# A change to a kernel

A Trainium2 kernel in raw Bass. Each change is traced through the code before it is run; then its result is given, and at the end why.

## The inputs

From the reference program:

~~~python
D_MODEL = 1024
BATCH = 1
SEQ = 512
DEPTH = 1
N_Q_HEADS = 16
N_KV_HEADS = 2
HEAD_DIM = 64
Q_GROUP = N_Q_HEADS // N_KV_HEADS
WINDOW = 128
BLOCK = 128
ATTN_W = N_Q_HEADS * HEAD_DIM
KV_W = N_KV_HEADS * HEAD_DIM
N_BUCKETS = 32
MAX_DISTANCE = 128
LRU_W = D_MODEL
LRU_BLOCKS = 8
LRU_BW = LRU_W // LRU_BLOCKS
CONV_W = 4
LRU_C = 8.0
N_EXPERTS = 16
N_GROUPS = 4
EXPERTS_PER_GROUP = N_EXPERTS // N_GROUPS
TOP_K = 2
EXPERT_FF = 512
ALPHA = (2 * DEPTH) ** 0.25
BETA = (8 * DEPTH) ** -0.25
LN_EPS = 1e-5
IN_SPLITS = (ATTN_W, KV_W, KV_W, LRU_W, LRU_W, D_MODEL, D_MODEL)
IN_W = sum(IN_SPLITS)
kernel_name = "hybrid_swa_rglru_grouped_moe_deepnorm_adaln"
~~~

The reference program's inputs, by name, type and shape:

~~~text
x: float32 [1, 512, 1024]
c: float32 [1, 1024]
ada_w: float32 [1, 1024, 6144]
ada_b: float32 [1, 6144]
w_in: float32 [1, 1024, 5376]
attn_sink: float32 [1, 16]
rel_bias: float32 [32, 16]
conv_w: float32 [1, 4, 1024]
conv_b: float32 [1, 1024]
lru_wa: float32 [1, 8, 128, 128]
lru_ba: float32 [1, 1024]
lru_wx: float32 [1, 8, 128, 128]
lru_bx: float32 [1, 1024]
lru_lambda: float32 [1, 1024]
w_out: float32 [1, 1024, 1024]
ln1_g: float32 [1, 1024]
ln1_b: float32 [1, 1024]
router_w: float32 [1024, 16]
router_b: float32 [16]
moe_w_gate: float32 [1, 16, 1024, 512]
moe_w_up: float32 [1, 16, 1024, 512]
moe_w_down: float32 [1, 16, 512, 1024]
ln2_g: float32 [1, 1024]
ln2_b: float32 [1, 1024]
~~~

## The kernel

This version passes the check below. Parts that the changes do not touch are left out, as marked.

~~~python
import math
from contextlib import ExitStack
import numpy as np
import concourse.bass as bass
from concourse import mybir
ALU = mybir.AluOpType
ACT = mybir.ActivationFunctionType
AX = mybir.AxisListType
F32 = mybir.dt.float32
F32R = mybir.dt.float32r
I32 = mybir.dt.int32
U32 = mybir.dt.uint32
P = 128
D = 1024
KT = D // P
T = 512
NT = T // P
NQ, HD = 16, 64
WIN = 128
NBUCKET, MAXDIST = 32, 128
NE, GRP, EPG = 16, 4, 4
FF = 512
FT = FF // P
ALPHA = 2 ** 0.25
EPS = 1e-5
LRU_C = 8.0
MASKED = -1e30
COL_Q, COL_K, COL_V, COL_LX = 0, 1024, 1152, 1280
COL_LG, COL_GA, COL_GB = 2304, 3328, 4352
TILES = ([("k", 0, COL_K), ("v", 0, COL_V)]
         + [("lx", i, COL_LX + P * i) for i in range(KT)]
         + [("q", i, COL_Q + P * i) for i in range(KT)]
         + [("lg", i, COL_LG + P * i) for i in range(KT)]
         + [("gb", i, COL_GB + P * i) for i in range(KT)]
         + [("ga", i, COL_GA + P * i) for i in range(KT)])
NPROJ = len(TILES)
AT = {(kind, i): s for s, (kind, i, _) in enumerate(TILES)}
NSLOT = NPROJ + 1
SPLITS = ([[s + 2] for s in range(39)] + [[41, 42], [43, 44], [45, 46], [47, 48], [49]])
NU = 16
START = [13 + (3 * n) // 2 for n in range(NU)]
UNIT_AT = {s: n for n, s in enumerate(START)}
NA2 = 16
A2_BUFS = 3
A2_AT = [2 + n // 2 for n in range(NA2 // 2)]
A2_BUF = [n % 3 for n in range(NA2 // 2)] + [2, 0, 1, 0, 1, 0, 2, 0]
A2_ROUND = [A2_BUF[:n].count(b) for n, b in enumerate(A2_BUF)]
A2_DVE = [4 + m for m in range(8)]
A2_SUM = [9, 12]
SUB = 32
NOVER = 31
NBLK = NE + NOVER
TCOL = NBLK + 5
NSLOTS = 3
C_ID, C_LOW, C_HOT, C_TOK, C_EXP, C_LT, C_GT, C_COLG, C_SEL, C_END = 0, 128, 256, 640, 644, 660, 676, 692, 693, 709
C_IOTA, C_ROW, C_FLIP = C_END, C_END + 64, C_END + 64 + P
FIRST, MORE, LAST, NUM = 0, NE, 2 * NE, 3 * NE
def constants():
    c = np.zeros((P, C_END + 64 + 2 * P), np.float32)
    c[:, C_ID:C_ID + P] = np.eye(P)
    c[:, C_LOW:C_LOW + P] = np.triu(np.ones((P, P)), 1)
    dist = np.arange(383) - 127
    exact = NBUCKET // 2
    d = np.maximum(dist, 0)
    df = np.maximum(d, 1).astype(np.float32)
    large = exact + (np.log(df / exact) / math.log(MAXDIST / exact) * (NBUCKET - exact)).astype(np.int32)
    bucket = np.where(d < exact, d, np.minimum(large, NBUCKET - 1))
    for j in range(383):
        if 0 <= dist[j] < WIN:
            c[bucket[j], C_HOT + j] = 1.0
        else:
            c[NBUCKET, C_HOT + j] = MASKED
    c[NBUCKET, C_HOT + 383] = MASKED
# ... lines 74 to 83 left out
def hybrid_layer(nc, x, c, ada_w, ada_b, w_in, attn_sink, rel_bias, conv_w, conv_b, lru_wa, lru_ba,
                 lru_wx, lru_bx, lru_lambda, w_out, ln1_g, ln1_b, router_w, router_b, moe_w_gate,
                 moe_w_up, moe_w_down, ln2_g, ln2_b, consts, out):
    def dram(name, shape, dt=F32):
        return nc.dram_tensor(name, shape, dt, kind="Internal").ap()
# ... lines 89 to 93 left out
    with ctx:
        base = 16512
        top = [base]
        def region(nbytes):
            at = top[0]
            top[0] += nbytes
            assert top[0] <= 229344, top[0]
            return at
        def at(offset, name, shape, dt=F32):
            size = 4 * int(np.prod(shape[1:]))
            assert offset + size <= 229344, name
            return nc.alloc_sbuf_tensor_at(name, shape, dt, offset=offset), offset + size
        KB = 1024
        R_S = region(5 * KB + 768)
        R_A = region(16 * KB)
        R_B = region(16 * KB)
        R_W = region(36 * KB)
        R_Q = region(16 * KB)
        R_U = region(32 * KB)
        R_Y = region(16 * KB)
        R_Z = region(32 * KB)
        R_T = region(38 * KB)
        def small(name, shape, dt=F32):
            t, end = at(small.at, name, shape, dt)
            small.at = (end + 31) // 32 * 32
            assert small.at <= R_A
            return t
        small.at = R_S
        cst = small("cst", [P, C_END])
        ident = cst[:, C_ID:C_ID + P]
        ones = small("ones", [P, P])
        pcol = small("pcol", [P, 64])
        k8 = small("k8", [P, KT])
# ... lines 127 to 199 left out
        assert o <= R_T + 8 * KB
        ada2 = [at(R_Z + 8 * KB * i, f"ada2_{i}", [P, 2 * D])[0] for i in range(A2_BUFS)]
        adab2, _ = at(R_Z + 24 * KB, "adab2", [P, 2, 512])
        mod2row, _ = at(R_Z + 28 * KB, "mod2row", [P, 2, 512])
        ln1row, _ = at(R_T + 12 * KB, "ln1row", [P, 2, 512])
        zrow, _ = at(R_Z, "zrow", [P, D])
# ... lines 206 to 217 left out
        def route(name, shape, dt=F32):
            t, route.at = at(route.at, name, shape, dt)
            route.at = (route.at + 31) // 32 * 32
            return t
# ... lines 222 to 284 left out
        psum = ctx.enter_context(nc.psum_tensor("psum", [P, 8, 512], F32))
        bank = [psum[:, i, :] for i in range(8)]
        scores = psum[:, 2:4, :].rearrange("p a (b s) -> p a b s", b=2)
        ptps = psum[:, 4:6, :].rearrange("p a (b h q) -> p a b h q", b=2, h=2)
        XB = (1, 2, 3, 5)
        def sem(name):
            return ctx.enter_context(nc.semaphore(name))
# ... lines 292 to 309 left out
        names = """setup_done pcol_ps bvec_ps xT_ps u_even u_odd mod1_ps mod1_sb u_hi u_lo split_hi split_lo proj_ps evac
            pcol_sb exp_small dve_order c_done bvec_sb conv_done lr_ps li_ps er_done ti_done
            ix_done ta_done m2_done sqrt_done h_done sc_ps mod1_row logit_done exp_done pt_ps pt_sb o_ps pn_done
            ya_done sq_done g_arg g_tanh gelu_done yb_done y_done y_hi y_lo ada2_used ada2_acc
            mod2_raw mod2_row wout_ps ln_sqrt_in ln_sqrt x1_done u2_done u2T_ps u2T_sb part_ps part_sb logits_ps
            rt_exp_in rt_exp m_done pos_ps ctrl_done pool_went pe_went y_zero z_done idx_ready onehots idx_ps slotw wcol_ps
            fin_z fin_s fin_sqrt xT_m_ps xgs_rdy xs_rdy gu_ps silu_done h_done_m
            hT_ps hT_sb d_ps y_ev fin_n fin_out v_ps v_sb idn_done pool_in t_done""".split()
        S = {n: sem(n) for n in names}
# ... lines 319 to 326 left out
        def load_gate_up(sp, e, slot, half):
            ks = slice(4 * half, 4 * half + 4)
            for m, v in enumerate((wg_v, wu_v)):
                sp.dma_start(wgu[slot][m][:, ks, :], v[e][:, ks, :]).then_inc(gu_in[slot][half], 16)
        def load_down(sp, e, slot):
            for half in range(2):
                sp.dma_start(wdn[slot][:, 2 * half:2 * half + 2, :], wd_v[e][:, half, :, :]).then_inc(dn_in[slot], 16)
        @block.sync
        def _(sp):
# ... lines 336 to 340 left out
            def load_tile(t):
                if t >= 3:
                    sp.wait_ge(S["split_lo"], t - 2)
                if t < NPROJ:
                    col = TILES[t][2]
                    sp.dma_start(raw[t % 3][:, :].rearrange("p (k n) -> p k n", k=KT),
                                 w_in_v[:, :, col:col + P]).then_inc(raw_in[t % 3], 16)
                else:
                    k = t - NPROJ
                    sp.dma_start(raw[t % 3][:, :], w_out[0, k * P:(k + 1) * P, :]).then_inc(raw_in[t % 3], 16)
            for t in range(3):
                load_tile(t)
            sp.wait_ge(S["bvec_sb"], 1)
            sp.dma_start(bias_vec_d, bvec[:, :]).then_inc(bias_dma, 16)
            sp.wait_ge(bias_dma, 16)
            def load_bias(hg):
                if hg >= 2:
                    sp.wait_ge(S["logit_done"], 4 * (hg - 1))
                for par in range(2):
                    src = bass.AP(bias_vec_d.tensor, (4 * hg + par) * 384, [[1, P], [2 * 384, 2], [1, 256]])
                    sp.dma_start(bias[hg % 2][:, par, :, :], src).then_inc(bias_in[hg % 2], 16)
            sp.wait_ge(S["mod1_ps"], 8)
            sp.dma_start(wax[:, 0, :, :], lru_wa[0].rearrange("h i j -> i h j")).then_inc(lruw_in, 16)
            sp.dma_start(wax[:, 1, :, :], lru_wx[0].rearrange("h i j -> i h j")).then_inc(lruw_in, 16)
            for t in range(3, NPROJ + KT):
                load_tile(t)
                if t == 10:
                    load_bias(0)
                if t == START[4] - 3:
                    sp.wait_ge(S["mod2_row"], 2)
                    load_bias(1)
                if t == START[8] - 1:
                    load_bias(2)
                if t == START[12] - 1:
                    load_bias(3)
                if t == 17:
                    for h in range(2):
                        sp.wait_ge(S["mod2_row"], h + 1)
                        for g in range(4):
                            sp.dma_start(mod_d[h, g:g + 1, :], mod2row[32 * g:32 * g + 1, h, :]).then_inc(mod2_out, 16)
            sp.wait_ge(mod2_out, 16 * 8)
            mod_flat = mod_d.rearrange("h g n -> (h g n)")
            def row_of(i):
                return mod_flat[i * D:(i + 1) * D].partition_broadcast(P)
            sp.wait_ge(S["proj_ps"], NPROJ - 2)
            sp.dma_start(gate1r[:, :], row_of(0)).then_inc(rows_in, 16)
            sp.dma_start(a2r[:, :], row_of(3)).then_inc(rows_in, 16)
            sp.wait_ge(S["proj_ps"], NPROJ - 1)
            sp.dma_start(b2r[:, :], row_of(1)).then_inc(rows_in, 16)
            sp.wait_ge(S["proj_ps"], NPROJ)
            for t in range(NT):
                sp.dma_start(x1[:, t, :], x[0, t * P:(t + 1) * P, :]).then_inc(x1_in, 16)
            sp.wait_ge(S["y_lo"], KT)
            load_gate_up(sp, 0, 0, 0)
            load_gate_up(sp, 0, 0, 1)
            load_down(sp, 0, 0)
            sp.wait_ge(S["wout_ps"], 2 * NT)
            sp.dma_start(iota[:, :], consts[:, C_IOTA:C_IOTA + 64 + P]).then_inc(iota_in, 16)
            for g in range(4):
                sp.dma_start(gate2c[32 * g:32 * g + 32, :],
# ... lines 401 to 416 left out
            sp.dma_start(be2r[:, :], ln2_b[0].partition_broadcast(P)).then_inc(rows_in, 16)
            def refill(e, slot, last):
                sp.wait_ge(S["gu_ps"], last + 1)
                load_gate_up(sp, e, slot, 0)
                load_gate_up(sp, e, slot, 1)
                sp.wait_ge(S["d_ps"], last + 1)
                load_down(sp, e, slot)
            with sp.Fori(1, 5) as trip:
                for slot in range(NSLOTS):
                    last = sp.value_load(ctrl[0:1, bass.ds(3 * trip + (LAST + slot - 3), 1)], min_val=0, max_val=NBLK - 1)
                    refill(3 * trip + slot, slot, last)
            last = sp.value_load(ctrl[0:1, LAST + 12:LAST + 13], min_val=0, max_val=NBLK - 1)
            refill(15, 0, last)
            for t in range(NT):
                sp.wait_ge(S["fin_out"], t + 1)
# ... lines 432 to 434 left out
        def _(pool):
# ... lines 436 to 438 left out
            pool.dma_start(flip[:, :], consts[:, C_FLIP:C_FLIP + P]).then_inc(flip_in, 16)
            for n in range(NA2):
                j, half = (n // 2, n % 2) if n < 8 else (4 + n % 4, (n - 8) // 4)
                if n == A2_BUFS:
                    for h in range(2):
# ... lines 444 to 454 left out
                if 3 <= n < 11:
                    pool.wait_ge(S["ada2_used"], n - 2)
                if n == 11:
                    pool.wait_ge(S["ada2_acc"], 2)
# ... lines 459 to 462 left out
                if n == 14:
                    pool.wait_ge(S["ada2_used"], 9)
                if n == 15:
                    pool.wait_ge(S["ada2_acc"], 6)
                pool.dma_start(ada2[A2_BUF[n]][:, :], ada_v[:, j, (2 + 2 * half) * D:(4 + 2 * half) * D])\
                    .then_inc(ada2_sem[A2_BUF[n]], 16)
            pool.wait_ge(S["ada2_used"], 10)
            pool.memset(zrow[:, :], 0.0).then_inc(S["z_done"], 1)
            pool.wait_ge(S["z_done"], 1)
# ... lines 472 to 479 left out
            def gather(par):
                pool.indirect_dma_start(xring[par][:, :], None, u2_g,
                                        bass.IndirectOffsetOnAxis(ap=idn[par][:, 0:1], axis=0)).then_inc(gath[par], 16)
# ... lines 483 to 503 left out
            for t in range(NT):
                at_row = [bass.IndirectOffsetOnAxis(ap=yrow[:, r, t:t + 1], axis=0) for r in range(2)]
                if t == 0:
                    pool.indirect_dma_start(fin[t][1][:, :], None, y_d, at_row[0]).then_inc(fgather[t], 16)
                else:
                    pool.indirect_dma_start(x1[:, t, :], None, y_d, at_row[0], compute_op=ALU.add).then_inc(fgather[t], 16)
                pool.indirect_dma_start(fin[t][2][:, :], None, y_d, at_row[1]).then_inc(fgather[t], 16)
        @block.scalar
        def _(act):
            A = act.activation
# ... lines 514 to 533 left out
            def split(t):
                act.wait_ge(raw_in[t % 3], 16 * (t // 3 + 1))
                if t < NPROJ:
# ... lines 537 to 539 left out
                    A(whi[t % 3][:, :, :], raw[t % 3][:, :].rearrange("p (k n) -> p k n", k=KT), ACT.Copy)\
                        .then_inc(S["split_hi"], 1)
                else:
                    k = t - NPROJ
                    act.wait_ge(mod2_out, 16 * 8)
# ... lines 545 to 550 left out
            for k in range(KT):
                bias_, scale_ = mod1[:, k:k + 1], mod1[:, 8 + k:9 + k]
                if k % 2 == 1:
                    act.wait_ge(S["u_odd"], k // 2 + 1)
                    A(uh[:, k, :], uT[:, k, :], ACT.Copy).then_inc(S["u_hi"], 1)
                else:
                    act.wait_ge(S["xT_ps"], k + 1)
                    A(uh[:, k, :], bank[XB[k % 4]], ACT.Identity, bias=bias_, scale=scale_).then_inc(S["u_hi"], 1)
# ... lines 559 to 562 left out
            def evacuate(s):
# ... lines 564 to 581 left out
                elif kind == "gb":
# ... lines 583 to 585 left out
                    A(gt[i % 2][:, :], b, ACT.Tanh, scale=0.5).then_inc(S["evac"], 1)
                else:
                    act.wait_ge(S["yb_done"], min(KT, KT - 1 + i))
                    if i >= 2:
                        act.wait_ge(S["y_done"], i - 1)
                    A(gt[i % 2][:, :], b, ACT.Tanh, scale=0.5).then_inc(S["evac"], 1)
            for s in range(NPROJ + 2):
# ... lines 593 to 595 left out
                if n is not None:
# ... lines 597 to 599 left out
                    if n % 4 == 0:
                        A(ptb[:, :, :, 0, :], ptps[:, :, :, 0, :], ACT.Copy).then_inc(S["pt_sb"], 1)
                    else:
                        A(ptb[:, :, :, :, :], ptps[:, :, :, :, :], ACT.Copy).then_inc(S["pt_sb"], 1)
                i = s - 5
# ... lines 605 to 610 left out
                if 0 <= i < KT:
                    act.wait_ge(S["li_ps"], i + 1)
                    A(ix[:, i, :], bank[7], ACT.Sigmoid, bias=pcol[:, 48 + i:49 + i]).then_inc(S["ti_done"], 1)
                    act.wait_ge(S["er_done"], i + 1)
                    A(yb[:, i, :], dec[:, i, :], ACT.Tanh, scale=k8[:, i:i + 1]).then_inc(S["t_done"], 1)
# ... lines 616 to 622 left out
                if s in (6, 8):
                    h = 1 if s == 6 else 0
                    act.wait_ge(S["v_ps"], 5 - h)
                    A(kk[h][:, :], bank[4 + h], ACT.Copy).then_inc(S["v_sb"], 1)
# ... lines 627 to 645 left out
                if n is not None:
                    act.wait_ge(S["logit_done"], n + 1)
                    hi = P if n % 4 == 0 else 256
                    for a in range(2):
                        for b in range(2):
# ... lines 651 to 658 left out
            def ln_sqrt(t):
                act.wait_ge(S["ln_sqrt_in"], t + 1)
                A(rstd[:, t:t + 1], aggr[:, t, 1:2], ACT.Sqrt, bias=epst[:, 0:1]).then_inc(S["ln_sqrt"], 1)
            def store_u2(t):
                act.wait_ge(S["u2_done"], t + 1)
                act.dma_start(u2_d[t * P:(t + 1) * P, :], u2[t][:, :]).then_inc(u2_st[t % 2], 16)
            def u2_columns(t):
                if t >= 2:
                    act.wait_ge(S["part_ps"], t - 1)
                for half in range(2):
                    act.wait_ge(S["u2T_ps"], 2 * t + half + 1)
                    A(u2T[t % 2][:, 4 * half:4 * half + 4, :], bank[4 + half].rearrange("p (k n) -> p k n", k=4), ACT.Copy)\
                        .then_inc(S["u2T_sb"], 1)
            def logit_parts(t):
                act.wait_ge(S["part_ps"], t + 1)
                if t >= 1:
                    act.wait_ge(S["logits_ps"], t)
                A(lgT[:, :], bank[6][:, 128:256], ACT.Copy).then_inc(S["part_sb"], 1)
# ... lines 677 to 696 left out
            def gated(b):
                act.wait_ge(S["gu_ps"], b + 1)
                A(hsil[64:128, :], psum[0:64, 0, 0:256], ACT.Silu).then_inc(S["silu_done"], 1)
            def x_columns(b, again=True):
                act.wait_ge(S["xT_m_ps"], b + 2)
                if again:
                    act.wait_ge(S["xs_rdy"], b)
                A(xs[:, :, :, :], bank[1][:, 0:256].rearrange("p (c j i) -> p c j i", c=2, j=4), ACT.Copy)\
                    .then_inc(S["xs_rdy"], 1)
            def y_store(b, q):
                act.wait_ge(S["y_ev"], b + 2)
                for g in range(4):
                    act.dma_start(y_v[g, bass.ds(b * SUB, SUB), :], ysb[q][32 * g:32 * g + 32, :]).then_inc(y_st[q], 16)
            x_columns(0, again=False)
            for b in range(4):
                gated(b)
# ... lines 713 to 724 left out
            def moments(t):
                z, spare = fin[t][0][:, :], fin[t][1][:, :]
                act.wait_ge(S["fin_z"], t + 1)
                A(fsum[:, t, 1:2], fsum[:, t, 0:1], ACT.Copy, scale=-1.0 / D).then_inc(S["fin_s"], 1)
                act.wait_ge(S["fin_s"], 2 * t + 1)
                A(spare, z, ACT.Square, bias=fsum[:, t, 1:2], accum_out=fsum[:, t, 2:3]).then_inc(S["fin_s"], 1)
                act.wait_ge(S["fin_s"], 2 * t + 2)
                A(rstd[:, t:t + 1], fsum[:, t, 2:3], ACT.Sqrt, bias=epst[:, 0:1], scale=1.0 / D).then_inc(S["fin_sqrt"], 1)
# ... lines 733 to 736 left out
        def _(dve):
            V = nc.vector
            n_order = [0]
            def mark(ins):
                n_order[0] += 1
                ins.then_inc(S["dve_order"], 1)
                return n_order[0]
            def chain(ins):
                dve.wait_ge(S["dve_order"], mark(ins))
            V.memset(ones[:, :], 1.0).then_inc(S["setup_done"], 1)
            V.memset(rbs[NBUCKET:NBUCKET + 1, :], 1.0).then_inc(S["setup_done"], 1)
            V.memset(xpad[:, 0:3], 0.0).then_inc(S["setup_done"], 1)
# ... lines 749 to 759 left out
            def split(t):
                dve.wait_ge(S["split_hi"], t + 1)
                if t < NPROJ:
                    r3 = raw[t % 3][:, :].rearrange("p (k n) -> p k n", k=KT)
                    V.tensor_tensor(wlo[t % 3][:, :, :], r3, whi[t % 3][:, :, :].bitcast(F32), ALU.subtract)\
                        .then_inc(S["split_lo"], 1)
                else:
                    k = t - NPROJ
                    V.tensor_tensor(wol[k][:, :], raw[t % 3][:, :], woh[k][:, :].bitcast(F32), ALU.subtract)\
                        .then_inc(S["split_lo"], 1)
# ... lines 770 to 778 left out
            def u_low(k):
                dve.wait_ge(S["u_hi"], k + 1)
                if k % 2 == 0:
                    dve.wait_ge(S["u_even"], k // 2 + 1)
                else:
                    dve.wait_ge(S["u_odd"], k // 2 + 1)
                V.tensor_tensor(ul[:, k, :], uT[:, k, :], uh[:, k, :].bitcast(F32), ALU.subtract).then_inc(S["u_lo"], 1)
# ... lines 786 to 789 left out
                u_low(k)
                u_low(k + 1)
                if k == 0:
                    split(0)
            split(1)
            dve.wait_ge(S["u_lo"], KT)
            dve.wait_ge(S["exp_small"], 2)
            chain(V.tensor_scalar(tiny[:, 3, :], tiny[:, 1, :], 2.0, None, ALU.add))
            chain(V.reciprocal(tiny[:, 3, :], tiny[:, 3, :]))
            chain(V.tensor_tensor(tiny[:, 3, :], tiny[:, 3, :], tiny[:, 1, :], ALU.mult))
            chain(V.tensor_tensor(tiny[:, 4, :], tiny[:, 3, :], tiny[:, 3, :], ALU.mult))
            chain(V.tensor_scalar(tiny[:, 5, :], tiny[:, 4, :], 1.0 / 19, 1.0 / 17, ALU.mult, ALU.add))
            for m in (15, 13, 11, 9, 7, 5, 3, 1):
                chain(V.tensor_tensor(tiny[:, 5, :], tiny[:, 5, :], tiny[:, 4, :], ALU.mult))
                chain(V.tensor_scalar(tiny[:, 5, :], tiny[:, 5, :], 1.0 / m, None, ALU.add))
            chain(V.scalar_tensor_tensor(tiny[:, 5, :], tiny[:, 5, :], 2.0, tiny[:, 3, :], ALU.mult, ALU.mult))
            chain(V.scalar_tensor_tensor(tiny[:, 5, :], tiny[:, 2, :], 0.0, tiny[:, 5, :], ALU.max, ALU.add))
            mark(V.tensor_scalar(k8[:, :], tiny[:, 5, :], LRU_C, None, ALU.mult))
            mark(V.tensor_scalar(nk8[:, :], tiny[:, 5, :], -LRU_C, None, ALU.mult))
            dve.wait_ge(S["setup_done"], 5)
            dve.wait_ge(S["pool_in"], 16 * 2)
            chain(V.tensor_copy(sinkp[:, :].rearrange("p (g a b) -> p g a b", g=4, a=2),
                                sinkt[:, :].rearrange("p (g b a) -> p g a b", g=4, a=2)))
            for s in range(NPROJ + 2):
                if s == A2_SUM[-1] + 1:
                    dve.wait_ge(S["ada2_used"], 10)
                    dve.wait_ge(late_in, 16 * 14)
                    for h in range(2):
                        V.tensor_tensor(mod2row[:, h, :], bank[2 + h], adab2[:, h, :], ALU.add).then_inc(S["mod2_raw"], 1)
                    dve.wait_ge(S["mod2_raw"], 2)
                    gate1_, shift2, scale2 = mod2row[0:64, 0, :], mod2row[64:P, 0, :], mod2row[64:P, 1, :]
                    g1_, b1_ = ln1row[64:P, 0, :], ln1row[64:P, 1, :]
                    chain(V.tensor_scalar(scale2, scale2, 1.0, None, ALU.add))
                    mark(V.tensor_scalar(gate1_, gate1_, 0.5, None, ALU.mult))
                    chain(V.tensor_tensor(b1_, b1_, scale2, ALU.mult))
                    V.tensor_tensor(scale2, scale2, g1_, ALU.mult).then_inc(S["mod2_row"], 1)
                    V.tensor_tensor(shift2, shift2, b1_, ALU.add).then_inc(S["mod2_row"], 1)
                n = UNIT_AT.get(s - 2)
                if n is not None:
                    r = n % 4
                    dve.wait_ge(S["exp_done"], 5 * (n + 1))
                    chain(V.tensor_tensor(rden[:, r, :], rsum[:, r, :], sm[:, r, :], ALU.add))
                    chain(V.reciprocal(rden[:, r, :], rden[:, r, :]))
                    for a in range(2):
                        for b in range(2):
                            v = ssb[n % 2][:, a, b, 0:P if r == 0 else 256]
                            V.tensor_scalar(v, v, rden[:, r, 2 * a + b:2 * a + b + 1], None, ALU.mult)\
                                .then_inc(S["pn_done"], 1)
                n = UNIT_AT.get(s - 1)
                if n is not None:
                    hg, first = n // 4, n % 4 == 0
                    hi = P if first else 256
                    r, sl = n % 4, ssb[n % 2][:, :, :, 0:hi]
                    dve.wait_ge(S["sc_ps"], n + 1)
                    dve.wait_ge(bias_in[hg % 2], 32 * (hg // 2 + 1))
# ... lines 845 to 854 left out
                    V.tensor_tensor(sm[:, r, :], sinkp[:, 4 * hg:4 * hg + 4], mx[:, r, :], ALU.subtract)\
                        .then_inc(S["logit_done"], 1)
                for t in SPLITS[s]:
                    split(t)
                i = s - 5
                if 0 <= i < KT:
                    dve.wait_ge(S["ti_done"], i + 1)
                    V.tensor_tensor(ix[:, i, :], ix[:, i, :], xc[i % 2][:, :], ALU.mult).then_inc(S["ix_done"], 1)
                i = s - 3
                if 0 <= i < KT:
                    dve.wait_ge(S["evac"], AT["lx", i] + 1)
                    v = xc[i % 2]
                    if i >= 2:
                        dve.wait_ge(S["li_ps"], i - 1)
                        dve.wait_ge(S["ix_done"], i - 1)
                    chain(V.tensor_scalar(v[:, :], xpad[:, 0:T], pcol[:, i:i + 1], pcol[:, 32 + i:33 + i],
                                          ALU.mult, ALU.add))
                    for j in range(1, 4):
                        ins = V.scalar_tensor_tensor(v[:, :], xpad[:, j:j + T], pcol[:, 8 * j + i:8 * j + i + 1],
                                                     v[:, :], ALU.mult, ALU.add)
                        if j < 3:
                            chain(ins)
                        else:
                            ins.then_inc(S["conv_done"], 1)
                if s in A2_DVE:
                    m = A2_DVE.index(s)
                    b, a, j = A2_BUF[8 + m], 2 - m // 4, 4 + m % 4
                    dve.wait_ge(ada2_sem[b], 16 * (A2_ROUND[8 + m] + 1))
                    if m % 4 == 0:
                        V.tensor_scalar(ada2[a][:, :], ada2[a][:, :], cact[:, j:j + 1], None, ALU.mult).then_inc(S["ada2_acc"], 1)
                    else:
                        dve.wait_ge(S["ada2_acc"], m)
                        V.scalar_tensor_tensor(ada2[a][:, :], ada2[b][:, :], cact[:, j:j + 1], ada2[a][:, :],
                                               ALU.mult, ALU.add).then_inc(S["ada2_acc"], 1)
                if 14 <= s <= 16:
                    for i in ((0, 1), (2, 3, 4), (5, 6, 7))[s - 14]:
                        dve.wait_ge(S["ta_done"], i + 1)
                        k_ = mark(V.tensor_tensor(tt[i % 2][:, :], dec[:, i, :], dec[:, i, :], ALU.mult))
                        dve.wait_ge(S["dve_order"], k_)
                        V.scalar_tensor_tensor(yb[:, i, :], tt[i % 2][:, :], 1.0, yb[:, i, :], ALU.add, ALU.mult)\
                            .then_inc(S["m2_done"], 1)
                i = s - 18
                if 0 <= i < KT:
                    dve.wait_ge(S["sqrt_done"], 1)
                    dve.wait_ge(S["ix_done"], i + 1)
                    chain(V.scalar_tensor_tensor(ix[:, i, :], ix[:, i, :], 1.0, yb[:, i, :], ALU.mult, ALU.mult))
                    V.tensor_tensor_scan(yb[:, i, :], dec[:, i, :], ix[:, i, :], 0.0, ALU.mult, ALU.add)\
                        .then_inc(S["h_done"], 1)
                i = s - (AT["lg", 0] + 1)
                if 0 <= i < KT:
# ... lines 905 to 934 left out
            def by_k(row):
                return row[:, :].rearrange("t (p k) -> t p k", k=KT)
# ... lines 937 to 968 left out
            def ranks(out3, in3, n):
                i_of = in3.unsqueeze(3).to_broadcast([P, n, 4, 4])
                j_of = in3.unsqueeze(2).to_broadcast([P, n, 4, 4])
                ge = cge[:, 0:16 * n].rearrange("p (g i j) -> p g i j", i=4, j=4)
                flat = cge[:, 0:16 * n].rearrange("p (g m) -> p g m", m=16)
                chain(V.tensor_tensor(ge, i_of, j_of, ALU.subtract))
                chain(V.tensor_tensor(flat, flat, cst[:, C_LT:C_LT + 16].unsqueeze(1).to_broadcast([P, n, 16]), ALU.is_ge))
                chain(V.tensor_reduce(out3, cge[:, 0:16 * n].rearrange("p (g i j) -> p g j i", i=4, j=4), AX.X, ALU.add))
# ... lines 977 to 988 left out
            two = [P, 2, NT, NE]
            def of_choice(out_, v4):
                chain(V.tensor_tensor(t128[:, :, :, :], r2[:, :, :, :], v4, ALU.mult))
                return mark(V.tensor_reduce(out_, t128[:, :, :, :], AX.X, ALU.add))
            k_ = of_choice(wr[:, :, :], sc[:, :, :].unsqueeze(1).to_broadcast(two))
            dve.wait_ge(S["dve_order"], k_)
# ... lines 995 to 1012 left out
            dve.wait_ge(S["dve_order"], k_ovc)
            k_ovi = mark(V.tensor_tensor_scan(ovi[:, :], ones[:, 0:NE], ovc[:, :], 0.0, ALU.mult, ALU.add))
            dve.wait_ge(S["dve_order"], k_wb)
            within = cgt[:, 0:15 * 2 * NT].rearrange("p (m j) -> p m j", j=15)
# ... lines 1017 to 1054 left out
            def gate_times_up(b):
                dve.wait_ge(S["silu_done"], b + 1)
                V.tensor_tensor(h_sb[64:128, :], psum[64:128, 0, 0:256], hsil[64:128, :], ALU.mult).then_inc(S["h_done_m"], 1)
            def h_columns(b, again=True):
                dve.wait_ge(S["hT_ps"], b + 1)
                if again:
                    dve.wait_ge(S["hT_sb"], b)
                V.tensor_copy(hT[:, :, :, :], bank[2][:, 0:128].rearrange("p (c a i) -> p c a i", c=2, a=2))\
                    .then_inc(S["hT_sb"], 1)
            def settle(t):
                z = x1[:, t, :]
                chain(V.scalar_tensor_tensor(z, z, aggr[:, t, 0:1], g1r[:, :], ALU.subtract, ALU.mult))
                V.scalar_tensor_tensor(z, z, rstd[:, t:t + 1], b1r[:, :], ALU.mult, ALU.add).then_inc(S["x1_done"], 1)
# ... lines 1068 to 1070 left out
            def y_weighted(b, q, stored):
                dve.wait_ge(S["d_ps"], b + 1)
                dve.wait_ge(y_st[q], stored)
                V.scalar_tensor_tensor(ysb[q][:, :], bank[3][:, 0:256], wcol[:, bass.ds(b, 1)], gate2c[:, :],
                                       ALU.mult, ALU.mult).then_inc(S["y_ev"], 1)
# ... lines 1076 to 1082 left out
            nblk = dve.value_load(ctrl[0:1, NUM:NUM + 1], min_val=NE, max_val=NBLK)
            last = dve.value_load(ctrl[0:1, LAST + NE - 1:LAST + NE], min_val=NE - 1, max_val=NBLK - 1)
            with dve.Fori(NT, nblk, 4) as b:
                for j in range(4):
                    h_columns(b + (j - 1))
                    gate_times_up(b + j)
                    if j == 0:
                        y_weighted(b - 1, 3, b * 16)
                    else:
                        y_weighted(b + (j - 1), j - 1, b * 16 + 64)
            more_quads = last // 4
            h_columns(more_quads * 4 + 3)
            y_weighted(more_quads * 4 + 3, 3, more_quads * 64 + 64)
            dve.wait_ge(rows_in, 16 * 5)
            dve.wait_ge(S["x1_done"], NT)
            def residual(t):
                z, ya_, yb_ = fin[t]
                dve.wait_ge(fgather[t], 32)
                if t == 0:
                    chain(V.tensor_tensor(x1[:, t, :], x1[:, t, :], ya_[:, :], ALU.add))
                V.tensor_tensor_reduce(z[:, :], x1[:, t, :], yb_[:, :], 1.0, 0.0, ALU.add, ALU.add, fsum[:, t, 0:1])\
                    .then_inc(S["fin_z"], 1)
            def normalise(t):
                z, ya_, yb_ = fin[t]
                dve.wait_ge(S["fin_sqrt"], t + 1)
                chain(V.reciprocal(rstd[:, t:t + 1], rstd[:, t:t + 1]))
                chain(V.scalar_tensor_tensor(z[:, :], z[:, :], fsum[:, t, 1:2], g2r[:, :], ALU.add, ALU.mult))
                V.scalar_tensor_tensor(z[:, :], z[:, :], rstd[:, t:t + 1], be2r[:, :], ALU.mult, ALU.add)\
                    .then_inc(S["fin_out"], 1)
            residual(0)
            for t in range(NT):
                if t + 1 < NT:
                    residual(t + 1)
                normalise(t)
        @block.tensor
        def _(pe):
            mmul = nc.tensor.matmul
            pe.sem_inc(S["xT_m_ps"], 1)
            pe.wait_ge(const_in, 16)
            pe.wait_ge(param_in, 16 * 9)
            nc.tensor.transpose(bank[7][:, 0:64], prm[:, :], ident[0:64, 0:64]).then_inc(S["pcol_ps"], 1)
            pe.wait_ge(S["setup_done"], 5)
            pe.wait_ge(S["pool_in"], 16 * 2)
            mmul(psum[0:NQ, 6, 0:384], rbs[:, :], cst[0:NBUCKET + 1, C_HOT:C_HOT + 384], start=True, stop=True)\
                .then_inc(S["bvec_ps"], 1)
            def modulate(j, weights, out_, done, turn=0):
                for g in range(4):
                    r = 32 * ((g + turn) % 4)
                    ins = mmul(out_[r:r + 32, :], cact[:, j:j + 1].to_broadcast([P, 32]),
                               weights[:, g * 512:(g + 1) * 512], start=(j == 0), stop=(j == 7))
                ins.then_inc(done, 1)
            pe.wait_ge(S["c_done"], 1)
            for j in range(8):
                pe.wait_ge(ada1_sem[j], 16)
                modulate(j, ada1[:, j, :], bank[4], S["mod1_ps"])
            pe.wait_ge(S["mod1_row"], 1)
            for c in range(4):
                ins = nc.tensor.transpose(bank[0][:, c * P:(c + 1) * P], mod1row[:, c * P:(c + 1) * P], ident)
            ins.then_inc(S["mod1_ps"], 1)
            for k in range(KT):
                pe.wait_ge(x_in[k // 4], 16)
                if k >= 4:
                    pe.wait_ge(S["u_hi"], k - 3)
                    pe.wait_ge(S["u_even"], (k - 4) // 2 + 1)
                    if k % 2 == 1:
                        pe.wait_ge(S["u_odd"], (k - 4) // 2 + 1)
                for t in range(NT):
                    ins = nc.tensor.transpose(bank[XB[k % 4]][:, t * P:(t + 1) * P], x_sb[:, t, k * P:(k + 1) * P], ident)
                ins.then_inc(S["xT_ps"], 1)
            def project(s):
                h, l = whi[s % 3], wlo[s % 3]
                pe.wait_ge(S["split_lo"], s + 1)
                if s >= 2:
                    pe.wait_ge(S["evac"], s - 1)
                elif s == 1:
                    pe.wait_ge(S["u_lo"], KT)
                for k in range(KT):
                    if s == 0:
                        pe.wait_ge(S["u_lo"], k + 1)
                    mmul(bank[s % 2], h[:, k, :], uh[:, k, :], start=(k == 0), stop=False)
                    mmul(bank[s % 2], h[:, k, :], ul[:, k, :], start=False, stop=False)
                    ins = mmul(bank[s % 2], l[:, k, :], uh[:, k, :], start=False, stop=(k == KT - 1))
                ins.then_inc(S["proj_ps"], 1)
            for s in range(NPROJ):
                project(s)
                for n in range(NA2 // 2):
                    if A2_AT[n] == s:
                        pe.wait_ge(ada2_sem[A2_BUF[n]], 16 * (A2_ROUND[n] + 1))
                        modulate(n // 2, ada2[A2_BUF[n]], bank[2 + n % 2], S["ada2_used"], 2 * (n % 2))
                if s in A2_SUM:
                    h = A2_SUM.index(s)
                    pe.wait_ge(S["ada2_acc"], 4 * h + 4)
                    for g in range(4):
                        r = 32 * ((g + 2 * h) % 4)
                        ins = mmul(bank[2 + h][r:r + 32, :], ones[:, 0:32], ada2[2 - h][:, g * 512:(g + 1) * 512],
                                   start=False, stop=True)
                    ins.then_inc(S["ada2_used"], 1)
                if s == 3:
                    pe.wait_ge(S["evac"], 2)
                    pe.wait_ge(flip_in, 16)
                    for t in range(NT):
                        ins = nc.tensor.transpose(bank[4][:, t * P:(t + 1) * P], kk[1][:, t * P:(t + 1) * P], ident)
                    ins.then_inc(S["v_ps"], 1)
                    for t in range(NT):
                        ins = nc.tensor.transpose(bank[5][:, t * P:(t + 1) * P], tt[0][:, t * P:(t + 1) * P], ident)
                    ins.then_inc(S["v_ps"], 1)
                if s == 5:
                    pe.wait_ge(S["v_sb"], 2)
                    mmul(bank[4], flip[:, :], tt[0][:, :], start=True, stop=True).then_inc(S["v_ps"], 1)
                if s in (5, 7):
                    h = 1 if s == 5 else 0
                    if h == 0:
                        pe.wait_ge(S["v_sb"], 4)
                    for t in range(NT):
                        cols_ = kk[0][:, t * P + 64 * h:t * P + 64 * h + 64]
                        for g in range(2):
                            ins = mmul(psum[64 * g:64 * g + 64, 4 + h, (NT - 1 - t) * P:(NT - t) * P], cols_, flip[:, :],
                                       start=True, stop=True)
                    ins.then_inc(S["v_ps"], 1)
                n = UNIT_AT.get(s - 3)
                if n is not None:
# ... lines 1204 to 1206 left out
                    if n >= 1:
                        pe.wait_ge(S["ya_done"], n)
                    halves = [0] if blk_ == 0 else [0, 1]
                    for half in halves:
                        for a in range(2):
                            ins = mmul(psum[64 * a:64 * a + 64, 6, 0:256].rearrange("p (b q) -> p b q", b=2),
                                       vv[:, blk_ - half, kv * HD:(kv + 1) * HD], ptb[:, a, :, half, :],
                                       start=(half == 0), stop=(half == halves[-1]))
                    ins.then_inc(S["o_ps"], 1)
                n = UNIT_AT.get(s - 2)
                if n is not None:
# ... lines 1218 to 1220 left out
                    for a in range(2):
                        for b in range(2):
                            for half in ([0] if n % 4 == 0 else [0, 1]):
                                ins = nc.tensor.transpose(ptps[:, a, b, half, :],
                                                          ssb[n % 2][:, a, b, half * P:(half + 1) * P], ident)
                    ins.then_inc(S["pt_ps"], 1)
                n = UNIT_AT.get(s)
                if n is not None:
                    hg, blk_ = n // 4, n % 4
                    j0, hi = (3 - blk_) * P, P if blk_ == 0 else 256
                    pe.wait_ge(S["evac"], AT["q", 2 * hg + 1] + 1)
                    pe.wait_ge(S["v_sb"], 5)
                    if n == 0:
                        pe.wait_ge(S["mod2_raw"], 2)
                    if n >= 1:
                        pe.wait_ge(S["logit_done"], n)
                    for b in range(2):
                        for a in range(2):
                            rows_ = slice(64 * a, 64 * a + 64)
                            ins = mmul(scores[:, a, b, 0:hi], q_sb[rows_, 2 * hg + b, blk_ * P:(blk_ + 1) * P],
                                       kk[hg // 2][rows_, j0:j0 + hi], start=True, stop=True)
                    ins.then_inc(S["sc_ps"], 1)
                i = s - 4
                if 0 <= i < KT:
                    pe.wait_ge(S["conv_done"], i + 1)
                    pe.wait_ge(lruw_in, 32)
                    if i >= 1:
                        pe.wait_ge(S["er_done"], i)
                        pe.wait_ge(S["ti_done"], i)
                    mmul(bank[6], wax[:, 0, i, :], xc[i % 2][:, :], start=True, stop=True).then_inc(S["lr_ps"], 1)
                    mmul(bank[7], wax[:, 1, i, :], xc[i % 2][:, :], start=True, stop=True).then_inc(S["li_ps"], 1)
            def to_router(t):
                pe.wait_ge(S["u2_done"], t + 1)
                for half in range(2):
                    if t >= 1:
                        pe.wait_ge(S["u2T_sb"], 2 * t - 1 + half)
                    for k in range(4 * half, 4 * half + 4):
                        ins = nc.tensor.transpose(psum[:, 4 + half, (k % 4) * P:(k % 4 + 1) * P],
                                                  u2[t][:, k * P:(k + 1) * P], ident)
                    ins.then_inc(S["u2T_ps"], 1)
            def logit_parts(t):
                if t == 0:
                    pe.wait_ge(late_in, 16 * 14)
                if t >= 1:
                    pe.wait_ge(S["part_sb"], t)
                for half in range(2):
                    pe.wait_ge(S["u2T_sb"], 2 * t + half + 1)
                    for g in range(4):
                        ins = mmul(psum[32 * g:32 * g + 32, 6, 128:256], rw[:, 4 * half + g, :], u2T[t % 2][:, 4 * half + g, :],
                                   start=(half == 0), stop=(half == 1), skip_group_check=True)
                ins.then_inc(S["part_ps"], 1)
            def logits(t):
                pe.wait_ge(S["part_sb"], t + 1)
                o_ = bank[6][:, t * NE:(t + 1) * NE]
                mmul(o_, ones[0:1, :], rbr[:, :], start=True, stop=False, skip_group_check=True)
                mmul(o_, lgT[:, :], cst[:, C_SEL:C_SEL + NE], start=False, stop=True, skip_group_check=True)\
                    .then_inc(S["logits_ps"], 1)
            def out_product(t, n, k):
                o_ = bank[2 * (t % 2) + n]
                a, b = yh[:, k, t * P:(t + 1) * P], yl[:, k, t * P:(t + 1) * P]
                cols = slice(n * 512, (n + 1) * 512)
                mmul(o_, a, woh[k][:, cols], start=(k == 0), stop=False)
                mmul(o_, a, wol[k][:, cols], start=False, stop=False)
                return mmul(o_, b, woh[k][:, cols], start=False, stop=(k == KT - 1))
            def out_tile(t):
                if t == 1:
# ... lines 1287 to 1307 left out
            taken = mm[:, :, :].rearrange("p t e -> p (t e)")
            mmul(bank[7][:, 0:64], cst[:, C_LOW:C_LOW + P], taken, start=True, stop=False, skip_group_check=True)
            for t in range(1, NT):
                mmul(bank[7][:, NE * t:64], ones[:, :], taken[:, 0:64 - NE * t], start=False, stop=(t == NT - 1),
                     skip_group_check=True)
            for t in range(NT):
                ins = mmul(bank[7][:, 64:80], ones[:, :], mm[:, t, :], start=(t == 0), stop=(t == NT - 1), skip_group_check=True)
            ins.then_inc(S["pos_ps"], 1)
            for t in range(NT):
                for r in range(2):
                    pe.wait_ge(S["onehots"], 2 * t + r + 1)
                    ins = mmul(bank[7][:, 128:128 + TCOL], at_pos[:, r, t, :], at_blk[:, r, t, :],
                               start=(t == 0 and r == 0), stop=(t == NT - 1 and r == 1), skip_group_check=True)
            ins.then_inc(S["idx_ps"], 1)
            def slot_weights():
                for t in range(NT):
                    for r in range(2):
                        pe.wait_ge(S["slotw"], 2 * t + r + 1)
                        ins = mmul(bank[7][:, 256:256 + TCOL], at_pos[:, r, t, :].bitcast(F32), at_w[:, r, t, :],
                                   start=(t == 0 and r == 0), stop=(t == NT - 1 and r == 1), skip_group_check=True)
                ins.then_inc(S["wcol_ps"], 1)
            slot_weights()
            def x_transpose(b):
                pe.wait_ge(S["xgs_rdy"], b + 1)
                for c in range(2):
                    ins = nc.tensor.transpose(bank[1][:, c * P:(c + 1) * P], xgs[:, c * P:(c + 1) * P], ident)
                ins.then_inc(S["xT_m_ps"], 1)
            def h_transpose(b):
                pe.wait_ge(S["h_done_m"], b + 1)
                pe.sem_inc(S["pe_went"], 1)
                for c in range(2):
                    ins = nc.tensor.transpose(bank[2][:, c * 64:(c + 1) * 64], h_sb[64:128, bass.ds(c, P, 2)],
                                              ident[64:128, 64:128])
                ins.then_inc(S["hT_ps"], 1)
            def gate_up(b, slot, landed=None):
                pe.wait_ge(S["xs_rdy"], b + 1)
                for k in range(KT):
                    if landed is not None and k % 4 == 0:
                        pe.wait_ge(gu_in[slot][k // 4], landed)
                    for g in range(4):
                        ins = mmul(psum[32 * g:32 * g + 32, 0, 0:256], xs[:, k % 2, k // 2, :],
                                   wgu[slot][g // 2][:, k, (g % 2) * 256:(g % 2) * 256 + 256],
                                   start=(k == 0), stop=(k == KT - 1))
                ins.then_inc(S["gu_ps"], 1)
            def down(b, slot, landed):
                pe.wait_ge(S["hT_sb"], b + 1)
                pe.wait_ge(S["y_ev"], b + 1)
                pe.wait_ge(dn_in[slot], landed)
                for k in range(FT):
                    for g in range(4):
                        ins = mmul(psum[32 * g:32 * g + 32, 3, 0:256], hT[:, k % 2, k // 2, :],
                                   wdn[slot][:, k, g * 256:(g + 1) * 256], start=(k == 0), stop=(k == FT - 1))
                ins.then_inc(S["d_ps"], 1)
            def more_blocks(first, more, slot, landed):
                with pe.If(more > 0):
                    with pe.Fori(0, more) as j:
                        b = first + 1 + j
                        h_transpose(b - 1)
                        gate_up(b, slot)
                        x_transpose(b + 1)
                        down(b - 1, slot, landed)
# ... lines 1369 to 1374 left out
            with pe.Fori(0, 5) as trip:
                for n, (slot, prev) in enumerate(((1, 0), (2, 1), (0, 2))):
                    first = pe.value_load(ctrl[0:1, bass.ds(3 * trip + (FIRST + n + 1), 1)], min_val=1, max_val=NBLK - 1)
                    more = pe.value_load(ctrl[0:1, bass.ds(3 * trip + (MORE + n + 1), 1)], min_val=0, max_val=NOVER)
                    landed = trip * 32 + (64 if slot == 0 else 32)
                    h_transpose(first - 1)
                    gate_up(first, slot, landed)
# ... lines 1382 to 1387 left out
            pe.wait_ge(S["d_ps"], nblk)
            for done in ("gu_ps", "xT_m_ps", "hT_ps", "d_ps"):
                pe.sem_inc(S[done], 3)
_INS = ["x", "c", "ada_w", "ada_b", "w_in", "attn_sink", "rel_bias", "conv_w", "conv_b", "lru_wa", "lru_ba",
        "lru_wx", "lru_bx", "lru_lambda", "w_out", "ln1_g", "ln1_b", "router_w", "router_b", "moe_w_gate",
        "moe_w_up", "moe_w_down", "ln2_g", "ln2_b"]
def kernel(**inputs):
    import concourse.bacc as _bacc
    from concourse.bass_utils import run_bass_kernel_spmd as _run
    nc = _bacc.Bacc("TRN2", target_bir_lowering=False, num_devices=1)
    arrays, args = {}, []
    for name in _INS + ["consts"]:
        a = constants() if name == "consts" else np.ascontiguousarray(inputs[name])
        arrays[f"in_{name}_dram"] = a
        args.append(nc.dram_tensor(f"in_{name}_dram", a.shape, mybir.dt.from_np(a.dtype), kind="ExternalInput").ap())
    out = nc.dram_tensor("out_0_dram", (1, T, D), F32, kind="ExternalOutput").ap()
# ... lines 1404 to 1407 left out
~~~

## The check

Each version is built for the chip and then run in the instruction-level simulator with its race detector on. The run must end, and the outputs must be finite and agree with the reference within bounds. A version can fail by a data race, a semaphore race, a deadlock, NaN or inf, wrong values, a read of memory that it has not written, or a refusal by the build. The simulator fills memory that was never written with NaN and refuses most reads of bytes that still belong to an earlier tile.

## Change 1, to the kernel above

~~~diff
--- before.py
+++ after.py
@@ -42,11 +42,11 @@
 UNIT_AT = {s: n for n, s in enumerate(START)}
 NA2 = 16
 A2_BUFS = 3
-A2_AT = [2 + n // 2 for n in range(NA2 // 2)]
+A2_AT = [2 + (11 * n) // NA2 for n in range(NA2 // 2)]
 A2_BUF = [n % 3 for n in range(NA2 // 2)] + [2, 0, 1, 0, 1, 0, 2, 0]
 A2_ROUND = [A2_BUF[:n].count(b) for n, b in enumerate(A2_BUF)]
-A2_DVE = [4 + m for m in range(8)]
-A2_SUM = [9, 12]
+A2_DVE = [7, 8, 8, 9, 10, 11, 12, 13]
+A2_SUM = [10, 14]
 SUB = 32
 NOVER = 31
 NBLK = NE + NOVER
@@ -366,14 +366,14 @@
                 load_tile(t)
                 if t == 10:
                     load_bias(0)
-                if t == START[4] - 3:
+                if t == START[4] - 2:
                     sp.wait_ge(S["mod2_row"], 2)
                     load_bias(1)
                 if t == START[8] - 1:
                     load_bias(2)
                 if t == START[12] - 1:
                     load_bias(3)
-                if t == 17:
+                if t == 19:
                     for h in range(2):
                         sp.wait_ge(S["mod2_row"], h + 1)
                         for g in range(4):
@@ -811,12 +811,16 @@
             chain(V.tensor_copy(sinkp[:, :].rearrange("p (g a b) -> p g a b", g=4, a=2),
                                 sinkt[:, :].rearrange("p (g b a) -> p g a b", g=4, a=2)))
             for s in range(NPROJ + 2):
-                if s == A2_SUM[-1] + 1:
-                    dve.wait_ge(S["ada2_used"], 10)
+                if s == 13:
+                    dve.wait_ge(S["ada2_used"], 9)
                     dve.wait_ge(late_in, 16 * 14)
                     for h in range(2):
                         V.tensor_tensor(mod2row[:, h, :], bank[2 + h], adab2[:, h, :], ALU.add).then_inc(S["mod2_raw"], 1)
+                if s == A2_SUM[-1] + 1:
+                    dve.wait_ge(S["ada2_used"], 10)
                     dve.wait_ge(S["mod2_raw"], 2)
+                    V.tensor_tensor(mod2row[:, 1, :], bank[7], mod2row[:, 1, :], ALU.add).then_inc(S["mod2_raw"], 1)
+                    dve.wait_ge(S["mod2_raw"], 3)
                     gate1_, shift2, scale2 = mod2row[0:64, 0, :], mod2row[64:P, 0, :], mod2row[64:P, 1, :]
                     g1_, b1_ = ln1row[64:P, 0, :], ln1row[64:P, 1, :]
                     chain(V.tensor_scalar(scale2, scale2, 1.0, None, ALU.add))
@@ -876,8 +880,7 @@
                             chain(ins)
                         else:
                             ins.then_inc(S["conv_done"], 1)
-                if s in A2_DVE:
-                    m = A2_DVE.index(s)
+                for m in [m for m in range(8) if A2_DVE[m] == s]:
                     b, a, j = A2_BUF[8 + m], 2 - m // 4, 4 + m % 4
                     dve.wait_ge(ada2_sem[b], 16 * (A2_ROUND[8 + m] + 1))
                     if m % 4 == 0:
@@ -1125,11 +1128,11 @@
             pe.wait_ge(S["pool_in"], 16 * 2)
             mmul(psum[0:NQ, 6, 0:384], rbs[:, :], cst[0:NBUCKET + 1, C_HOT:C_HOT + 384], start=True, stop=True)\
                 .then_inc(S["bvec_ps"], 1)
-            def modulate(j, weights, out_, done, turn=0):
+            def modulate(j, weights, out_, done, turn=0, last=7):
                 for g in range(4):
                     r = 32 * ((g + turn) % 4)
                     ins = mmul(out_[r:r + 32, :], cact[:, j:j + 1].to_broadcast([P, 32]),
-                               weights[:, g * 512:(g + 1) * 512], start=(j == 0), stop=(j == 7))
+                               weights[:, g * 512:(g + 1) * 512], start=(j == 0), stop=(j == last))
                 ins.then_inc(done, 1)
             pe.wait_ge(S["c_done"], 1)
             for j in range(8):
@@ -1168,14 +1171,16 @@
                 for n in range(NA2 // 2):
                     if A2_AT[n] == s:
                         pe.wait_ge(ada2_sem[A2_BUF[n]], 16 * (A2_ROUND[n] + 1))
-                        modulate(n // 2, ada2[A2_BUF[n]], bank[2 + n % 2], S["ada2_used"], 2 * (n % 2))
+                        modulate(n // 2, ada2[A2_BUF[n]], bank[2 + n % 2], S["ada2_used"], 2 * (n % 2), 7 if n % 2 == 0 else 3)
                 if s in A2_SUM:
                     h = A2_SUM.index(s)
                     pe.wait_ge(S["ada2_acc"], 4 * h + 4)
+                    if h == 1:
+                        pe.wait_ge(S["ti_done"], KT)
                     for g in range(4):
                         r = 32 * ((g + 2 * h) % 4)
-                        ins = mmul(bank[2 + h][r:r + 32, :], ones[:, 0:32], ada2[2 - h][:, g * 512:(g + 1) * 512],
-                                   start=False, stop=True)
+                        ins = mmul(bank[7 if h else 2][r:r + 32, :], ones[:, 0:32], ada2[2 - h][:, g * 512:(g + 1) * 512],
+                                   start=(h == 1), stop=True)
                     ins.then_inc(S["ada2_used"], 1)
                 if s == 3:
                     pe.wait_ge(S["evac"], 2)
~~~

### Trace

1. Hunks in order.
 - Constants: `A2_AT`, `A2_DVE`, `A2_SUM` move the second modulation's matmuls, its DVE accumulation and its two column sums.
 - SP: `load_bias(1)` moves from t = 16 to t = 17, and the `mod_d` stores from 17 to 19.
 - DVE: banks 2 and 3 are evacuated at s = 13 after `ada2_used` 9. At s = 15 bank 7 is added into `mod2row[:, 1, :]`, with a third `mod2_raw`.
 - DVE: a list replaces `index`, so one s may run several m.
 - PE: `modulate` gains `last`.
 - PE: even n pass 7, odd n pass 3.
 - PE: sum 1 waits for `ti_done` 8 and goes to bank 7 with `start=True`.

2. Constants by hand. 11n // 16 for n = 0..7 is 0,0,1,2,2,3,4,4, so `A2_AT` = [2,2,3,4,4,5,6,6]. All eight n occur, in ascending order. `A2_BUF` = [0,1,2,0,1,2,0,1,2,0,1,0,1,0,2,0] is unchanged. START[0] = 13 and START[4] = 19, so the bias hunk's t is 17.

3. Do refills still meet the right release? Pool n = 8 (buffer 2) waits for `ada2_used` 6, which is modulate n = 5. n = 9 waits for 7 (n = 6), and n = 10 for 8 (n = 7). n = 11 (buffer 0) waits for `ada2_acc` 2, which is m = 1. n = 14 (buffer 2) waits for `ada2_used` 9, the first sum. n = 15 (buffer 0) waits for `ada2_acc` 6, m = 5. The waits for n = 12 and 13 are left out and unchanged. The increment order of both semaphores is unchanged too: eight modulates, sum 0, sum 1; and m = 0..7. The same counts therefore name the same events.

4. DVE accumulation. The old `A2_DVE.index(s)` would lose the second 8; the list gives [1, 2] at s = 8. m = 1 waits for `ada2_acc` 1 and reads buffer 0 into `ada2[2]`. m = 2 waits for `ada2_acc` 2 and reads buffer 1. m = 4 at s = 10 scales `ada2[1]` in place after round 3 of its load. m = 7 at s = 13 waits for `ada2_acc` 7. Each in-place read-after-write has its semaphore.

5. Does this schedule deadlock? m = 6 (DVE s = 12) needs load 14, which needs the sum at PE s = 10, which needs `ada2_acc` 4 from m = 3 at DVE s = 9. PE's `project(10)` needs `split_lo` 11, met by `split(10)` at DVE s = 8. All of these lie earlier. m = 7 (s = 13) needs load 15, hence m = 5 at s = 11. PE's sum at s = 14 needs m = 7, `ti_done` 8 and `split_lo` 15; `split(14)` is at DVE s = 12. DVE's new wait for `ada2_used` 10 comes at s = 15, after m = 7.

6. PE unit 0 at s = 13 waits for `mod2_raw` 2. DVE gives that at the start of its s = 13 on `ada2_used` 9, which needs PE s = 10 only. DVE at s = 14 then needs `sc_ps` 1 from PE s = 13. No edge points back. Had the evacuation stayed behind `ada2_used` 10, PE s = 13 and s = 14 would have closed a cycle; the split block prevents it.

7. `late_in` 14 is now awaited at s = 13, before m = 7. If a late load sat behind Pool's `ada2_used` 10, this would be a cycle. The Pool lines after `n == A2_BUFS` that would show it are left out. A block opened at n = 3 fits those loads, but no printed line decides it.

8. SP at t = 17 has issued tile 17 and waits for `mod2_row` 2 (DVE s = 15). DVE through s = 14 splits at most tile 16, and `load_tile(17)` needs `split_lo` 15, given at s = 12. ACT's exact lead in splitting is left out, but PE s = 14 and DVE s = 14 call for no tile above 16. The bias of group 1 is first read at DVE s = 20, so the delay is harmless. The `mod_d` stores at t = 19 follow that same wait; the final waits for `mod2_out` 128 stand after them.

9. Bank 7. The last LRU matmul there is i = 7 at PE s = 11. Its reader is ACT's `A(ix[:, i, :], bank[7], ACT.Sigmoid, ...)` with `ti_done`. Can sum 1 collide with it? `pe.wait_ge(S["ti_done"], KT)` waits for the eighth completion. Attention uses bank 6 for `o_ps`, 2 and 3 for scores, 4 and 5 for transposes. DVE reads bank 7 after `ada2_used` 10. The next printed PE write of bank 7 is the routing product, far behind DVE work it consumes. The Trainium skill's PSUM page counts any two engines in one bank and quadrant as a collision, and none meet here.

10. Accumulation flags. Bank 3 gets `start` at j = 0 and `stop` at j = 3, its last modulate, since odd n reach n // 2 = 3 only. Bank 2 stays open until sum 0 with `start=False, stop=True`. Bank 7 opens with `start=True`; the four matmuls take r = 64, 96, 0, 32, one quadrant each. By the PSUM page `first_mm` clears only the written quadrants, so none clears another's bits, and each is a complete group. The old LRU contents are overwritten.

11. Value. Bank 3 uses turn 2: g lands at row 32((g+2)%4). Bank 7 uses g + 2h = g + 2, the same rows. Bank 3 + `adab2` + bank 7 equals the former total up to rounding. Operands: one PSUM input, one SBUF input, fp32, all 128 partitions, output aliasing the SBUF input element for element. This is legal for DVE.

12. Order inside `mod2row`. The add waits for `mod2_raw` 2, increments it, and DVE waits for 3 before `scale2` is touched. PE's wait for 2 cannot be met by the third increment ahead of the second, since DVE itself waits for 2 first. `gate1_` is covered by the following `chain` wait, before `mod2_row`.

13. Lifetimes. `ada2[1]` and `ln1row` now live to s = 14 and 15, while unit 0's logits are written by DVE at s = 14. If `ssb` or `mx` shared the bytes at `R_T + 12 KB` or `R_Z + 8 KB`, this would corrupt values. Their addresses are in lines left out. `bias[1]` keeps its wait for `mod2_row` 2, so it is safe even on the bytes of `ln1row` or `ada2[1]`. `zrow` over `ada2[0]` still waits for `ada2_used` 10, after m = 7.

14. Weighing. No printed line gives a fault. The riskiest new access is sum 1 into bank 7, closed by the `ti_done` wait before it and `ada2_used` 10 after it. What remains is the unseen overlay of attention buffers on `ln1row` or `ada2[1]`, and the place of the late loads. The forecast is that the version passes.

Verdict before the run: it passes the check (chance of passing: 80 in 100).

### Result

The version passed the check. It also gave the right result on a Trainium2 chip.

## Why change 1 passed

A near version deadlocked:

~~~text
DeadlockException: Deadlock detected!
simulate(): machine quiescent with 25 timeline(s) still parked — deadlock:
  Core 0: DVE waits for an instruction of its own.
  The program has branches, so an instruction said to be still to come may never run.
  Core 0: DVE is stuck at I-1898 (TensorScalarPtr, kernel.py:891): ada2_acc (Sem199) is 2 and must be >= 3. DVE I-1898 (TensorScalarPtr, kernel.py:891) would add 1, but DVE is stuck at it; 4 more instructions would add to it.
  Core 0: ACT is stuck at I-898 (Activation, kernel.py:607): lr_ps (Sem172) is 6 and must be >= 7. PE I-3495 (Matm
~~~

From that version to this one:

~~~diff
--- before.py
+++ after.py
@@ -881,6 +881,5 @@
                         else:
                             ins.then_inc(S["conv_done"], 1)
-                if s in A2_DVE:
-                    m = A2_DVE.index(s)
+                for m in [m for m in range(8) if A2_DVE[m] == s]:
                     b, a, j = A2_BUF[8 + m], 2 - m // 4, 4 + m % 4
                     dve.wait_ge(ada2_sem[b], 16 * (A2_ROUND[8 + m] + 1))
~~~

The place most easily broken is the DVE accumulation. `A2_DVE = [7, 8, 8, 9, 10, 11, 12, 13]` puts m = 1 and m = 2 both at s = 8. The loop `for m in [m for m in range(8) if A2_DVE[m] == s]:` emits both. Each adds 1 to `ada2_acc`, so m = 3 at s = 9 meets `dve.wait_ge(S["ada2_acc"], m)` with the count at 3.

The near version kept `m = A2_DVE.index(s)`. In Python `index` returns the first match, so s = 8 gave only m = 1 and m = 2 was never emitted. Its message fits: `ada2_acc` "is 2 and must be >= 3", the stuck instruction "would add 1", and "4 more instructions would add to it", which are m = 4 to 7. Likely PE then stopped at s = 10, where sum 0 needs `ada2_acc` 4. That sum stands before LRU matmul i = 6, and ACT lacks `lr_ps` 7. The old `A2_DVE = [4 + m for m in range(8)]` had no repeated value, which protected `index` there.

The early evacuation at s = 13 also holds: it waits for `ada2_used` 9 and `late_in`, not for `ada2_used` 10, so PE unit 0 gets `mod2_raw` 2. Sum 1 enters bank 7 behind `ti_done` 8. The deciding rule comes from the code.

The trace in hindsight. The forecast was right. Step 4 decided it: it names the second 8 that `index` would lose and the list that emits m = 1 and 2. Steps 5 and 6 close the waits between engines.

Step 4 is false in "after round 3 of its load": `A2_ROUND[12]` is 4, since buffer 1 stands at 1, 4, 7 and 10, so the wait is 16 * 5 = 80.

Steps 3, 7, 8, 9 and 13 touch left-out lines: the Pool waits for n = 12 and 13, the late loads, ACT's splitting lead, other users of bank 7, the attention buffers' addresses. The simulator pass settles the doubts about deadlock and overlays for the simulator; the chip result was right too.

To carry over. When a schedule list indexed by loop step gains a repeated value, check every lookup such as `index` that returns one match, and recount the semaphore increments that later waits need.
